# A change to a kernel

A Trainium2 kernel in Tile for eight cores. Each change is traced through the code before it is run; then its result is given, and at the end why.

## The inputs

From the reference program:

~~~python
D_MODEL = 1024
BATCH = 1
SEQ = 1024
DEPTH = 1
N_META = 16
CHUNK = 64
GDN_HEADS = 8
GDN_DK = 128
GDN_DV = 128
RET_HEADS = 8
RET_DK = 128
RET_DV = 128
CONV_K = 4
D_FF = 2816
ROPE_BASE = 10000.0
EPS = 1e-6
GDN_QK = GDN_HEADS * GDN_DK
GDN_V = GDN_HEADS * GDN_DV
GDN_CONV = 2 * GDN_QK + GDN_V
RET_QK = RET_HEADS * RET_DK
RET_V = RET_HEADS * RET_DV
PROJ_SIZES = (GDN_CONV, GDN_V, GDN_HEADS, GDN_HEADS, RET_QK, RET_QK, RET_V, RET_V, D_MODEL, D_MODEL)
D_PROJ = sum(PROJ_SIZES)
kernel_name = "hybrid_gdn_retention_macaron_layer"
_drawn_inputs = setup_float32
def setup_float32(seed: int = 0) -> dict:
    key = jax.random.key(0)
    ks = jax.random.split(key, 20)
    f32 = jnp.float32
    nrm = lambda k, shape, scale: jax.random.normal(k, shape, f32) * scale
    gain = lambda k, shape: 1.0 + 0.02 * jax.random.normal(k, shape, f32)
    dt = jnp.exp(jax.random.uniform(ks[8], (DEPTH, GDN_HEADS), f32, math.log(1e-3), math.log(1e-1)))
    return {
        "x": nrm(ks[0], (BATCH, SEQ, D_MODEL), 1.0),
        "meta_tokens": nrm(ks[1], (N_META, D_MODEL), 1.0),
        "ffn1_norm": gain(ks[2], (DEPTH, D_MODEL)),
        "ffn1_w_in": nrm(ks[3], (DEPTH, D_MODEL, 2 * D_FF), D_MODEL ** -0.5),
        "ffn1_w_out": nrm(ks[4], (DEPTH, D_FF, D_MODEL), D_FF ** -0.5),
        "mix_norm": gain(ks[5], (DEPTH, D_MODEL)),
        "w_in": nrm(ks[6], (DEPTH, D_MODEL, D_PROJ), D_MODEL ** -0.5),
        "gdn_conv_w": nrm(ks[7], (DEPTH, CONV_K, GDN_CONV), CONV_K ** -0.5),
        "gdn_a_log": jnp.log(jax.random.uniform(ks[9], (DEPTH, GDN_HEADS), f32, 1.0, 16.0)),
        "gdn_dt_bias": dt + jnp.log(-jnp.expm1(-dt)),
        "gdn_out_norm": gain(ks[10], (DEPTH, GDN_DV)),
        "ret_out_norm": gain(ks[11], (DEPTH, RET_V)),
        "w_branch_gdn": nrm(ks[12], (DEPTH, GDN_V, D_MODEL), GDN_V ** -0.5),
        "w_branch_ret": nrm(ks[13], (DEPTH, RET_V, D_MODEL), RET_V ** -0.5),
        "w_out": nrm(ks[14], (DEPTH, D_MODEL, D_MODEL), D_MODEL ** -0.5),
        "ffn2_norm": gain(ks[15], (DEPTH, D_MODEL)),
        "ffn2_w_in": nrm(ks[16], (DEPTH, D_MODEL, 2 * D_FF), D_MODEL ** -0.5),
        "ffn2_w_out": nrm(ks[17], (DEPTH, D_FF, D_MODEL), D_FF ** -0.5),
        "final_norm": gain(ks[18], (D_MODEL,)),
    }
def setup_float32(seed=0):
    import zlib
    import numpy as np
    out = dict(_drawn_inputs(seed))
    spreads = {}
    factors = {'ffn1_norm': 5.529,
     'mix_norm': 3.383,
     'gdn_out_norm': 27.853,
     'ret_out_norm': 30.308,
     'ffn2_norm': 21.386,
     'final_norm': 8.453}
    for name, (base, spread) in spreads.items():
        noise = np.random.default_rng([zlib.crc32(name.encode()), seed]).standard_normal(out[name].shape)
        drawn = base * np.exp(spread * noise) if base else spread * noise
        out[name] = __import__('jax').numpy.asarray(drawn.astype(out[name].dtype))
    for name, factor in factors.items():
        out[name] = (out[name] * factor).astype(out[name].dtype)
    return out
def setup_inputs():
    return {k: jnp.asarray(v).astype(jnp.bfloat16) for k, v in setup_float32(0).items()}
~~~

## The kernel

This version passes the check below.

~~~python
from contextlib import ExitStack
import numpy as np
import ml_dtypes
import concourse.bass as bass
from concourse import mybir
from concourse.libnrt import ArmIdentity
from concourse.replica_groups import get_dma_mask_from_physical
BF = mybir.dt.bfloat16
F32 = mybir.dt.float32
AF = mybir.ActivationFunctionType
ALU = mybir.AluOpType
P = 128
EPS = 1e-6
ALL = ("core_a", "core_b", "hbm")
GROUPS = [list(range(8))]
ARMS = {ArmIdentity(k, n=128).logical: ArmIdentity(k, n=128) for k in range(128)}
NPOS = 1152
PAD = 112
MEND = 93856
EARLY = 65536
def input_shard_spec():
    return {
        "x": (None, ("core_a", "core_b"), None),
        "meta_tokens": (("core_a", "core_b"), None),
        "ffn1_w_out": (None, "hbm", None),
        "gdn_a_log": (None, ALL),
        "gdn_dt_bias": (None, ALL),
        "ret_out_norm": (None, ALL),
    }
def route(arm, rank):
    to = ARMS[arm.logical - arm.logical % 8 + rank]
    return to.pa, get_dma_mask_from_physical(arm.pa.phys, to.pa.phys)
def bf(a):
    return np.asarray(a, dtype=np.float32).astype(ml_dtypes.bfloat16)
def const_blocks():
    i = np.arange(P)
    eye = np.eye(P, dtype=np.float32)
    rot = np.zeros((P, P), np.float32)
    rot[i[1::2], i[0::2]] = -1.0
    rot[i[0::2], i[1::2]] = 1.0
    m_le = (i[:, None] <= i[None, :]).astype(np.float32)
    hide_gt = np.where(i[:, None] > i[None, :], -30000.0, 0.0)
    hide_ge = np.where(i[None, :] >= i[:, None], 30000.0, 0.0)
    levels = []
    for b in (1, 2, 4, 8, 16, 32, 64):
        blk = i // (2 * b)
        hi = (i // b) % 2
        levels.append(((blk[:, None] == blk[None, :]) & (hi[:, None] == 1) & (hi[None, :] == 0)).astype(np.float32))
    up1 = levels[0].T.copy()
    parts = [np.ones((P, P)), rot, m_le, hide_gt, hide_ge, 2.0 * eye, -up1, -levels[0]] + [-v for v in levels[1:]]
    f = [eye, m_le]
    return bf(eye), bf(np.concatenate(parts, 1)), np.concatenate(f, 1).astype(np.float32)
def rope_tables():
    inv = 1.0 / (10000.0 ** np.linspace(0.0, 1.0, 64))
    j = np.arange(1040, dtype=np.float64)
    ang = np.repeat(inv, 2)[:, None] * j[None, :]
    cos, sin = np.cos(ang), np.sin(ang)
    out = np.zeros((8, P, 4, NPOS), np.float64)
    for h in range(8):
        lg = np.log1p(-(2.0 ** (-5.0 - h)))
        up = np.exp(lg * (j - 520.0))
        dn = np.exp(-lg * (j - 520.0)) * P**-0.5
        for n, t in enumerate((cos * up, sin * up, cos * dn, sin * dn)):
            out[h, :, n, PAD:] = t
    return bf(out.reshape(8 * P, 4 * NPOS))
def kernel(tc, ins, outs):
    with tc.manual_schedule():
        build(tc, ins, outs)
def build(tc, ins, outs):
    nc = tc.nc
    V, S, G, T = nc.vector, nc.scalar, nc.gpsimd, nc.tensor
    out = outs[0]
    def mm(o, lhsT, rhs, st, sp):
        T.matmul(o, lhsT=lhsT, rhs=rhs, start=st, stop=sp)
    def dma(o, i):
        nc.sync.dma_start(out=o, in_=i)
    def sdma(o, i):
        nc.scalar.dma_start(out=o, in_=i)
    def tt(o, a, b, op):
        V.tensor_tensor(out=o, in0=a, in1=b, op=op)
    eye_np, cb_np, cf_np = const_blocks()
    eye_d = nc.inline_tensor(eye_np)
    cb_d = nc.inline_tensor(cb_np)
    cf_d = nc.inline_tensor(cf_np)
    rope_d = nc.inline_tensor(rope_tables())
    es = ExitStack()
    keep = es.enter_context(tc.sbuf_pool(name="keep", bufs=1))
    arena = es.enter_context(tc.sbuf_pool(name="arena", bufs=1))
    tmp = es.enter_context(tc.sbuf_pool(name="tmp", bufs=2))
    ps = es.enter_context(tc.psum_pool(name="ps", bufs=7))
    psS = es.enter_context(tc.psum_pool(name="psS", bufs=1))
    def bank(shape, dt=F32):
        return ps.tile(shape, dt, name="bank", tag="bank")
    def reg(start):
        pos = [start]
        def al(name, shape, dt=BF, at=None):
            n = int(np.prod(shape[1:])) * (2 if dt == BF else 4)
            n = (n + 31) // 32 * 32
            o = pos[0] if at is None else at
            t = arena.tile(shape, dt, name=name, offset=o)
            if at is None:
                pos[0] += n
            al.at[name] = o
            return t
        al.pos = pos
        al.at = {}
        return al
    eyet = keep.tile([P, P], BF, name="eyet")
    cb = keep.tile([P, 14, P], BF, name="cb")
    cf = keep.tile([P, 2, P], F32, name="cf")
    eye = eyet[:]
    ones, rotm, mle, hgt, hge, eye2, nup1, nlo1 = (cb[:, n, :] for n in range(8))
    nlvl = [None] + [cb[:, 8 + n, :] for n in range(6)]
    eyef, trif = cf[:, 0, :], cf[:, 1, :]
    nall = keep.tile([P, 8, 8 * 130], BF, name="nall")
    rv = keep.tile([P, 8, 130], BF, name="rv")
    send = keep.tile([P, 8, 130], BF, name="send")
    hown = keep.tile([P, 8, 130], F32, name="hown")
    n2T = keep.tile([P, 8, 130], BF, name="n2T")
    tga = keep.tile([P, 16, P], BF, name="tga")
    ysA = keep.tile([P, 8, P], BF, name="ysA")
    ysB = keep.tile([P, 8, P], BF, name="ysB")
    yrA = keep.tile([P, 8, P], BF, name="yrA")
    yrB = keep.tile([P, 8, P], BF, name="yrB")
    vecr = keep.tile([8, P], BF, name="vecr")
    vecs = keep.tile([18, P], BF, name="vecs")
    vecc = keep.tile([12, P], BF, name="vecc")
    vec = keep.tile([P, 38], F32, name="vec")
    w1, wm, w2 = vec[:, 0:8], vec[:, 8:16], vec[:, 16:24]
    gnw, rnw = vec[:, 24:25], vec[:, 25:26]
    eps = keep.tile([P, 1], F32, name="eps")
    eps4 = keep.tile([P, 1], F32, name="eps4")
    sml = keep.tile([P, 4], F32, name="sml")
    smlb = keep.tile([P, 2], BF, name="smlb")
    xss = keep.tile([P, 4], F32, name="xss")
    A0 = reg(0)
    wg = A0("wg", [P, 8, 1408])
    wu = A0("wu", [P, 8, 1408])
    wo1 = A0("wo1", [P, 11, 1024])
    xin = A0("xin", [P, 2, 1024])
    xmt = A0("xmt", [4, 1024])
    xsc = A0("xsc", [P, 2, 1024])
    xms = A0("xms", [4, 1024])
    n1T = A0("n1T", [P, 8, 260])
    act1 = A0("act1", [P, 11, 260])
    assert A0.pos[0] <= MEND, A0.pos
    Gr = reg(MEND)
    wgb = Gr("wgb", [P, 8, 1024])
    wga = Gr("wga", [P, 8, 1024])
    wh = Gr("wh", [P, 8, 1026])
    WHO = Gr.at["wh"]
    S.preload_act_table_set("natural_log_exp_and_others")
    pid = nc.sync.partition_id()
    hs = pid % 2
    dma(xin[:, 0, :], ins["x"][0, bass.ds(hs * 128, 128), :])
    dma(xin[:, 1, :], ins["x"][0, bass.ds((1 - hs) * 128, 128), :])
    dma(xmt[0:2, :], ins["meta_tokens"][bass.ds(hs * 2, 2), :])
    dma(xmt[2:4, :], ins["meta_tokens"][bass.ds((1 - hs) * 2, 2), :])
    sdma(vecr[:], ins["ffn1_norm"][0].rearrange("(k p) -> k p", p=P))
    sdma(eyet[:], eye_d[:, :])
    wrm = keep.tile([P, 512], BF, name="wrm")
    V.memset(wrm[:], 0.0)
    pwm = psS.tile([P, 512], F32, name="pwm", tag="sps0")
    for n in range(16):
        mm(pwm[:], wrm[:, 0:P], wrm[:], True, True)
    V.memset(eps[:], EPS)
    V.memset(eps4[:], 4 * EPS)
    win1 = ins["ffn1_w_in"][0].rearrange("(k p) f -> p k f", p=P)
    def ldw1(f0, f1):
        dma(wg[:, :, f0:f1], win1[:, :, bass.ds(hs * 1408 + f0, f1 - f0)])
        dma(wu[:, :, f0:f1], win1[:, :, bass.ds(hs * 1408 + 2816 + f0, f1 - f0)])
    ldw1(0, 256)
    ldw1(256, 640)
    ldw1(640, 1024)
    ldw1(1024, 1408)
    wo1_d = ins["ffn1_w_out"][0].rearrange("(k p) f -> p k f", p=P)
    for q in range(4):
        if q == 3:
            dma(cb[:], cb_d[:, :].rearrange("p (n q) -> p n q", q=P))
        dma(wo1[:, :, 256 * q : 256 * q + 256], wo1_d[:, :, 256 * q : 256 * q + 256])
    for n, nm in enumerate(("mix_norm", "ffn2_norm")):
        dma(vecs[8 * n : 8 * n + 8, :], ins[nm][0].rearrange("(k p) -> k p", p=P))
    dma(vecs[16:17, :], ins["gdn_out_norm"][:, :])
    dma(vecs[17:18, :], ins["ret_out_norm"][:, :])
    for n in range(3):
        dma(vecc[4 * n : 4 * n + 4, :], ins["gdn_conv_w"][0, :, bass.ds(pid * 128 + 1024 * n, 128)])
    dma(smlb[:, 0:1], ins["gdn_a_log"][0:1, 0:1].to_broadcast([P, 1]))
    dma(smlb[:, 1:2], ins["gdn_dt_bias"][0:1, 0:1].to_broadcast([P, 1]))
    dma(cf[:], cf_d[:, :].rearrange("p (n q) -> p n q", q=P))
    winm = ins["w_in"][0].rearrange("(k p) f -> p k f", p=P)
    def ldgate(w, c):
        for q in range(2):
            dma(w[:, :, 512 * q : 512 * q + 512], winm[:, :, c + 512 * q : c + 512 * q + 512])
    def ldwh(*cols):
        for c0, off in cols:
            dma(wh[:, :, c0 : c0 + 128], winm[:, :, bass.ds(pid * 128 + off, 128)])
    junk = act1[:].rearrange("p f n -> p (f n)")
    sq0, sq1 = junk[:, 0:1024], junk[:, 1024:2048]
    V.memset(xss[:], 1.0)
    S.activation(sq0, xin[:, 0, :], AF.Square, accum_out=xss[:, 0:1])
    V.scalar_tensor_tensor(out=sq1, in0=xin[:, 1, :], scalar=1.0, in1=xin[:, 1, :], op0=ALU.mult, op1=ALU.mult, accum_out=xss[:, 1:2])
    S.activation(junk[0:4, 0:1024], xmt[:], AF.Square, accum_out=xss[0:4, 2:3])
    S.activation(xss[:], xss[:], AF.Ln, bias=eps[:], scale=1.0 / 1024)
    S.activation(xss[:], xss[:], AF.Exp, scale=-0.5)
    S.preload_act_table_set("silu_and_others")
    V.tensor_scalar(out=xms[:], in0=xmt[:], scalar1=xss[0:4, 2:3], scalar2=None, op0=ALU.mult)
    for s in range(2):
        V.tensor_scalar(out=xsc[:, s, :], in0=xin[:, s, :], scalar1=xss[:, s : s + 1], scalar2=None, op0=ALU.mult)
    pv = bank([P, 8], BF)
    T.transpose(pv[:], vecr[:], eye[:8, :8])
    V.tensor_copy(vec[:, 0:8], pv[:])
    for k in range(8):
        ks = slice(k * P, (k + 1) * P)
        pt = bank([P, 260], BF)
        T.transpose(pt[:, 0:P], xsc[:, 0, ks], eye)
        T.transpose(pt[:, P : P + 4], xms[:, ks], eye[:4, :4])
        T.transpose(pt[:, P + 4 :], xsc[:, 1, ks], eye)
        if k % 2:
            V.tensor_scalar(out=n1T[:, k, :], in0=pt[:], scalar1=w1[:, k : k + 1], scalar2=None, op0=ALU.mult)
        else:
            S.activation(n1T[:, k, :], pt[:], AF.Copy, scale=w1[:, k : k + 1])
    for f in range(11):
        pg = bank([P, 260])
        pu = bank([P, 260])
        for k in range(8):
            mm(pg[:], wg[:, k, f * P : f * P + P], n1T[:, k, :], k == 0, k == 7)
        for k in range(8):
            mm(pu[:], wu[:, k, f * P : f * P + P], n1T[:, k, :], k == 0, k == 7)
        sg = tmp.tile([P, 260], BF, name="sg1", tag="sg1")
        S.activation(sg[:], pg[:], AF.Silu)
        tt(act1[:, f, :], sg[:], pu[:], ALU.mult)
    S.preload_act_table_set("natural_log_exp_and_others")
    for d in range(8):
        pd = bank([P, 130])
        for f in range(11):
            mm(pd[:], wo1[:, f, d * P : d * P + P], act1[:, f, 130:260], f == 0, f == 10)
        if d % 2:
            V.tensor_copy(send[:, d, :], pd[:])
        else:
            S.copy(send[:, d, :], pd[:])
    cm = tc.collective(replica_groups=GROUPS, shared_outs=[rv[:], nall[:], yrA[:], yrB[:]], sems=6)
    cc = es.enter_context(cm)
    s_pair, s_ag, s_ya, s_yb, s_o0, s_o1 = cc.sems
    for arm in tc.SwitchCoreId([mybir.EngineType.Pool], n=128):
        pa, mask = route(arm, (arm.logical % 8) ^ 1)
        cc.remote_dma(rv[:].rearrange("p k f -> p (k f)"), send[:].rearrange("p k f -> p (k f)"), remote_sem=s_pair, pid=pa.pnc, routing_id=pa.rid, dma_engine_mask=mask)
    cc.wait_inc(s_pair, 16, acquire=[rv[:]])
    G.memset(wgb[0:1, 0, 0:8], 0.0)
    ldgate(wgb, 9232)
    ldwh((128, 1024))
    dma(wh[:, :, 640:641], winm[:, :, bass.ds(pid + 4096, 1)])
    dma(wh[:, :, 641:642], winm[:, :, bass.ds(pid + 4104, 1)])
    class Norm:
        def __init__(self, src, n, dst, wcol, epst, hw):
            self.src, self.n, self.dst, self.wcol, self.epst, self.hw = src, n, dst, wcol, epst, hw
            self.pss = psS.tile([P, n], F32, name=f"pss{n}", tag="sps0")
            self.wait = []
        def feed(self, k):
            row = self.src[:, k, 0 : self.n]
            sq = tmp.tile([P, self.n], BF, name="sq", tag="sq", bufs=3)
            S.activation(sq[:], row, AF.Square)
            if k < 3:
                S.activation(self.hw[:, k, 0 : self.n], row, AF.Copy, scale=self.wcol[:, k : k + 1])
            self.wait.append((k, sq))
        def reduce(self):
            k, sq = self.wait.pop(0)
            mm(self.pss[:], ones, sq[:], k == 0, k == 7)
        def finish(self):
            while self.wait:
                self.reduce()
            rs = tmp.tile([P, self.n], F32, name="rs", tag="rs", bufs=1)
            S.activation(rs[:], self.pss[:], AF.Ln, bias=self.epst[:], scale=1.0 / 1024)
            S.activation(rs[:], rs[:], AF.Exp, scale=-0.5)
            for k in range(3):
                G.tensor_tensor(out=self.dst[:, k, 0 : self.n], in0=self.hw[:, k, 0 : self.n], in1=rs[:], op=ALU.mult)
            for k in range(3, 8):
                V.scalar_tensor_tensor(out=self.dst[:, k, 0 : self.n], in0=self.src[:, k, 0 : self.n], scalar=self.wcol[:, k : k + 1], in1=rs[:], op0=ALU.mult, op1=ALU.mult)
    hwt = tmp.tile([P, 3, 130], F32, name="hwt", bufs=1)
    pv = bank([P, 18], BF)
    T.transpose(pv[:], vecs[:], eye[:18, :18])
    pc = bank([P, 12], BF)
    T.transpose(pc[:], vecc[:], eye[:12, :12])
    V.tensor_copy(vec[:, 8:26], pv[:])
    V.tensor_copy(vec[:, 26:38], pc[:])
    nrm = Norm(hown, 130, n2T, wm, eps4, hwt)
    for d in range(8):
        pd = bank([P, 130])
        for f in range(11):
            mm(pd[:], wo1[:, f, d * P : d * P + P], act1[:, f, 0:130], f == 0, f == 10)
            if f == 0:
                mm(pd[:, 0:P], xin[:, 0, d * P : d * P + P], eye2, False, False)
                mm(pd[:, P:130], xmt[0:2, d * P : d * P + P], eye2[:2, :2], False, False)
        tt(hown[:, d, 0:P], pd[:, 0:P], rv[:, d, 2:130], ALU.add)
        tt(hown[:, d, P:130], pd[:, P:130], rv[:, d, 0:2], ALU.add)
        nrm.feed(d)
        if d > 1:
            nrm.reduce()
    nrm.finish()
    inc = cc.remote_dma_broadcast_einops(nall[:], n2T[:].rearrange("p k f -> p (k f)"), remote_sem=s_ag, repeat="R p f -> S p R f")
    G.memset(wh[0:1, 0, 642:650], 0.0)
    ldwh((642, 3072), (770, 7184), (898, 6160), (256, 2048), (512, 5136))
    nal = nall[:].rearrange("p r (k f) -> p r k f", k=8)
    V.tensor_copy(sml[:, 0:2], smlb[:])
    S.activation(sml[:, 2:3], sml[:, 0:1], AF.Exp)
    S.preload_act_table_set("silu_and_others")
    C9 = [P, 9, P]
    M = reg(0)
    kT, vT = (M(f"cT{n}", [P, NPOS]) for n in (1, 2))
    D2 = M("D2", C9)
    rqr = M("rqr", [P, 2, NPOS])
    rkt = M("rkt", C9)
    scT = M("scT", C9)
    Sr = M("Sr", [P, 8, P])
    qT = M("cT0", [P, NPOS])
    zr = M("zr", [P, 9, 256])
    rvt = M("rvt", C9)
    D1 = M("D1", C9)
    Am = M("Am", C9)
    M.pos[0] += 2304
    Um = M("Um", C9)
    QK = M("QK", C9)
    X = M("X", C9)
    Y = M("Y", C9)
    Qb = [M(f"Qb{n}", C9) for n in range(3)]
    vk = M("vk", [P, 9, 256])
    kd = M("kd", C9)
    EI = M("EI", [P, 8, P])
    yb = M("yb", [P, 8, P])
    ba = M("ba", [P, 2, 9], F32)
    sm = M("sm", [P, 24, 9], F32)
    assert M.pos[0] <= EARLY, M.pos
    E = reg(EARLY)
    raw = E("raw", [P, 3, 1044])
    diag = E("diag", [P, 12, P])
    nmt = E("nmt", [P, 8, P])
    rqk = E("rqk", [P, 2, NPOS])
    tab = E("tab", [P, 4, NPOS])
    assert E.pos[0] <= MEND, E.pos
    G.memset(nmt[:], 0.0)
    G.memset(raw[:, :, 0:4], 0.0)
    for t in (kT, vT, qT):
        G.memset(t[:, 0:PAD], 0.0)
    G.memset(rqk[:, :, 0:PAD], 0.0)
    for n in (4, 5, 6, 7, 8, 9, 10, 11, 0, 1, 2, 3):
        G.tensor_scalar(out=diag[:, n, :], in0=eye, scalar1=vec[:, 26 + n : 27 + n], scalar2=None, op0=ALU.mult)
    dma(tab[:], rope_d[bass.ds(pid * 128, 128), :].rearrange("p (n q) -> p n q", n=4))
    ldwh((384, 4112), (0, 0))
    ldgate(wga, 8208)
    def gate(w, pg, e, d):
        for k in range(8):
            mm(pg[:, e, :], w[:, k, d * P : d * P + P], n2T[:, k, 0:P], k == 0, k == 7)
    for q in range(2):
        pg = bank([P, 4, P])
        for e in range(4):
            gate(wgb, pg, e, 4 * q + e)
        S.activation(tga[:, 8 + 4 * q : 12 + 4 * q, :], pg[:], AF.Tanh, scale=0.5)
    cc.wait_inc(s_ag, inc, acquire=[nall[:]])
    Bx = reg(MEND)
    wbr = Bx("wbr", [P, 8, 1024])
    dma(wbr[:], ins["w_branch_ret"][0].rearrange("(k p) f -> p k f", p=P))
    V.tensor_copy(nmt[:, :, PAD:].rearrange("p k (r t) -> p k r t", t=2), nal[:, :, :, 128:130].rearrange("p r k t -> p k r t"))
    def proj(col, dst, base, part):
        if part < 2:
            pp = bank([P, 4, P])
            for k in range(8):
                mm(pp[:], wh[:, k, col : col + P], nal[:, 4 * part : 4 * part + 4, k, 0:P], k == 0, k == 7)
            j0 = base + 16 + 512 * part
            src, o = pp[:].rearrange("p a b -> p (a b)"), dst[:, j0 : j0 + 512]
        else:
            pp = bank([P, 16])
            for k in range(8):
                mm(pp[:], wh[:, k, col : col + P], nmt[:, k, PAD:], k == 0, k == 7)
            src, o = pp[:], dst[:, base : base + 16]
        def evac(eng):
            if eng is S:
                S.copy(o, src)
            else:
                V.tensor_copy(o, src)
        return evac
    def conv(n):
        for j0, w in ((0, 16), (16, 512), (528, 512)):
            pc = bank([P, w])
            for i in range(4):
                mm(pc[:], diag[:, 4 * n + i, :], raw[:, n, 1 + j0 + i : 1 + j0 + i + w], i == 0, i == 3)
            S.activation((qT, kT, vT)[n][:, PAD + j0 : PAD + j0 + w], pc[:], AF.Silu)
    rmn = tmp.tile([P, 9], F32, name="rmn", bufs=1)
    def zpass(c):
        pz = bank([P, 386])
        for k in range(8):
            lw = nmt[:, k, :] if c == 0 else nal[:, c - 1, k, 0:P]
            mm(pz[:], lw, wh[:, k, 640:1026], k == 0, k == 7)
        V.tensor_copy(ba[:, :, c], pz[:, 0:2])
        if c > 0:
            S.activation(zr[:, c, :], pz[:, 2:258], AF.Silu)
        jk = tmp.tile([P, P], BF, name="jk", tag="jk")
        S.activation(jk[:], pz[:, 258:386], AF.Copy, scale=1.0 / P, accum_out=rmn[:, c : c + 1])
        V.tensor_scalar(out=rvt[:, c, :], in0=pz[:, 258:386], scalar1=rmn[:, c : c + 1], scalar2=None, op0=ALU.subtract)
    def sc(n):
        return sm[:, n, :]
    (BETA, GG, L, GC, GL, NGL, HM, EG, SQ, KW, KD, EGL, T0, T1, MS, FA, S0, S1, S2, S3, V0, V1) = range(22)
    def colsq(t, eng):
        sqt = tmp.tile([P, NPOS], BF, name="sqt", tag="sqt", bufs=1)
        eng.tensor_tensor(out=sqt[:], in0=t[:], in1=t[:], op=ALU.mult)
        return sqt
    def colsum(sqt, o):
        pq = bank([P, 9])
        for c in range(9):
            mm(pq[:, c : c + 1], sqt[:, c * P : c * P + P], ones[:, 0:1], True, True)
        V.tensor_copy(sc(o), pq[:])
    for part in (2, 0, 1):
        proj(128, raw[:, 1, :], 4, part)(V)
    zpass(1)
    zpass(2)
    conv(1)
    for c in (3, 4):
        zpass(c)
    ksq = colsq(kT, V)
    for c in (5, 6, 7, 8):
        zpass(c)
    S.preload_act_table_set("natural_log_exp_and_others")
    colsum(ksq, L)
    zpass(0)
    evv = [proj(256, raw[:, 2, :], 4, 2), proj(256, raw[:, 2, :], 4, 0)]
    V.tensor_scalar(out=sc(S0), in0=ba[:, 0, :], scalar1=-1.0, scalar2=None, op0=ALU.mult)
    V.tensor_scalar(out=sc(S1), in0=ba[:, 1, :], scalar1=sml[:, 1:2], scalar2=None, op0=ALU.add)
    s01, s23, v01 = sm[:, S0 : S1 + 1, :], sm[:, S2 : S3 + 1, :], sm[:, V0 : V1 + 1, :]
    V.scalar_tensor_tensor(out=s23, in0=s01, scalar=-1.0, in1=s01, op0=ALU.mult, op1=ALU.min)
    S.activation(sc(L), sc(L), AF.Ln, bias=eps[:])
    S.activation(s23, s23, AF.Exp)
    S.activation(s23, s23, AF.Ln, bias=1.0)
    V.scalar_tensor_tensor(out=v01, in0=s01, scalar=0.0, in1=s23, op0=ALU.max, op1=ALU.add)
    V.tensor_scalar(out=sc(GG), in0=sc(V1), scalar1=sml[:, 2:3], scalar2=-1.0, op0=ALU.mult, op1=ALU.mult)
    V.tensor_scalar(out=sc(L), in0=sc(L), scalar1=-0.5, scalar2=None, op0=ALU.mult)
    S.activation(sc(BETA), sc(V0), AF.Exp, scale=-1.0)
    evv[0](S)
    evv[1](S)
    pG = bank([P, 9])
    mm(pG[:], trif, sc(GG), True, True)
    V.tensor_copy(sc(GC), pG[:])
    tt(sc(HM), sc(GC), sc(L), ALU.subtract)
    tt(sc(GL), sc(GC), sc(L), ALU.add)
    tt(sc(NGL), sc(L), sc(GC), ALU.subtract)
    def b3(t, n):
        return t.unsqueeze(1).to_broadcast([P, n, P])
    def d1mat(c0):
        r1 = bank([P, 3, P])
        for e in range(3):
            c = c0 + e
            mm(r1[:, e, :], sm[:, HM, c : c + 1].to_broadcast([P, P]), eyef, True, False)
            mm(r1[:, e, :], eye, hge, False, True)
        for e in range(3):
            c = c0 + e
            S.activation(D1[:, c, :], r1[:, e, :], AF.Exp, bias=sm[:, GL, c : c + 1], scale=-1.0)
    def d2mat(c0):
        r2 = bank([P, 3, P])
        for e in range(3):
            c = c0 + e
            mm(r2[:, e, :], sm[:, GC, c : c + 1].to_broadcast([P, P]), eyef, True, False)
            mm(r2[:, e, :], eye, hgt, False, True)
        for e in range(3):
            c = c0 + e
            S.activation(D2[:, c, :], r2[:, e, :], AF.Exp, bias=sm[:, NGL, c : c + 1])
        V.tensor_copy(sm[:, EGL, c0 : c0 + 3], r2[:, :, 127])
    def amat(c0):
        pgm = bank([P, 3, P])
        for e in range(3):
            kc = kT[:, (c0 + e) * P : (c0 + e + 1) * P]
            mm(pgm[:, e, :], kc, kc, True, True)
        for e in range(3):
            c = c0 + e
            V.scalar_tensor_tensor(out=Am[:, c, :], in0=pgm[:, e, :], scalar=sm[:, BETA, c : c + 1], in1=D1[:, c, :], op0=ALU.mult, op1=ALU.mult)
    def umat(c0):
        pu = bank([P, 3, P], BF)
        for e in range(3):
            T.transpose(pu[:, e, :], Am[:, c0 + e, :], eye)
        cs = slice(c0, c0 + 3)
        S.copy(Um[:, cs, :], pu[:])
        tt(X[:, cs, :], pu[:], b3(nup1, 3), ALU.mult)
    def ymat(c0):
        cs = slice(c0, c0 + 3)
        tt(Y[:, cs, :], Am[:, cs, :], b3(nlo1, 3), ALU.mult)
        tt(Y[:, cs, :], Y[:, cs, :], b3(eye, 3), ALU.add)
    for q in range(3):
        G.memset(Qb[q][:], 0.0)
    ev1 = proj(256, raw[:, 2, :], 4, 1)
    d1mat(0)
    d1mat(3)
    d1mat(6)
    amat(0)
    ymat(0)
    amat(3)
    ymat(3)
    umat(0)
    d2mat(0)
    amat(6)
    ymat(6)
    umat(3)
    d2mat(3)
    umat(6)
    d2mat(6)
    tt(X[:], X[:], b3(eye, 9), ALU.add)
    evq = [proj(512, rqk[:, 1, :], PAD, 2)]
    ev1(S)
    evq[0](V)
    evq.append(proj(512, rqk[:, 1, :], PAD, 0))
    S.activation(sc(EG), sc(GC), AF.Exp)
    S.activation(sc(KW), sc(GL), AF.Exp)
    tt(sc(KD), sc(EGL), sc(NGL), ALU.add)
    S.activation(sc(KD), sc(KD), AF.Exp)
    S.activation(sc(EGL), sc(EGL), AF.Exp)
    S.preload_act_table_set("silu_and_others")
    evq[1](S)
    tt(sc(KW), sc(KW), sc(BETA), ALU.mult)
    for c in range(8):
        G.tensor_scalar(out=EI[:, c, :], in0=eye, scalar1=sm[:, EGL, c : c + 1], scalar2=None, op0=ALU.mult)
    def bcn(n, c0, w):
        return sm[:, n, c0 : c0 + w].unsqueeze(2).to_broadcast([P, w, P])
    def ktok(c0, w):
        pk = bank([P, w, P], BF)
        for e in range(w):
            T.transpose(pk[:, e, :], kT[:, (c0 + e) * P : (c0 + e + 1) * P], eye)
        tt(vk[:, c0 : c0 + w, P:], pk[:], bcn(KW, c0, w), ALU.mult)
        tt(kd[:, c0 : c0 + w, :], pk[:], bcn(KD, c0, w), ALU.mult)
    def vtok(c0, w):
        pk = bank([P, w, P], BF)
        for e in range(w):
            T.transpose(pk[:, e, :], vT[:, (c0 + e) * P : (c0 + e + 1) * P], eye)
        tt(vk[:, c0 : c0 + w, 0:P], pk[:], bcn(BETA, c0, w), ALU.mult)
    def qkm(c0):
        pqk = bank([P, 4, P])
        for e in range(4):
            c = c0 + e
            mm(pqk[:, e, :], kT[:, c * P : c * P + P], qT[:, c * P : c * P + P], True, True)
        tt(QK[:, c0 : c0 + 4, :], pqk[:], D2[:, c0 : c0 + 4, :], ALU.mult)
    rparts = ((0, 512), (512, 1024), (1024, 1152))
    rab = {}
    def rmul(n, i):
        c0, c1 = rparts[i]
        w = c1 - c0
        bb = tmp.tile([P, 512], BF, name="rb", tag="rb", bufs=6)
        tt(bb[:, 0:w], rqk[:, n, c0:c1], tab[:, 2 * n + 1, c0:c1], ALU.mult)
        G.tensor_tensor(out=rqk[:, n, c0:c1], in0=rqk[:, n, c0:c1], in1=tab[:, 2 * n, c0:c1], op=ALU.mult)
        rab[n, i] = bb
    def rrot(n, i):
        c0, c1 = rparts[i]
        w = c1 - c0
        bb = rab[n, i]
        pr = bank([P, w])
        mm(pr[:], rotm, bb[:, 0:w], True, False)
        mm(pr[:], eye, rqk[:, n, c0:c1], False, True)
        S.copy(rqr[:, n, c0:c1], pr[:])
    def rkeys(c0):
        pt = bank([P, 3, P], BF)
        for e in range(3):
            c = c0 + e
            T.transpose(pt[:, e, :], rqr[:, 1, c * P : c * P + P], eye)
        S.copy(rkt[:, c0 : c0 + 3, :], pt[:])
    def rsc(c0):
        psc = bank([P, 4, P])
        for e in range(4):
            c = c0 + e
            mm(psc[:, e, :], rqr[:, 1, c * P : c * P + P], rqr[:, 0, c * P : c * P + P], True, True)
        tt(scT[:, c0 : c0 + 4, :], psc[:], b3(mle, 4), ALU.mult)
    def rsum(c0):
        pkv = bank([P, 4, P])
        for e in range(4):
            c = c0 + e
            for j in range(c):
                mm(pkv[:, e, :], rkt[:, j, :], rvt[:, j, :], j == 0, j == c - 1)
        S.copy(Sr[:, c0 - 1 : c0 + 3, :], pkv[:])
    rvar = tmp.tile([P, 8], F32, name="rvar", bufs=1)
    rbs = tmp.tile([P, 8], F32, name="rbs", bufs=1)
    rpo = {}
    def rout(c0):
        po = rpo[c0] = bank([P, 4, P])
        for e in range(4):
            c = c0 + e
            mm(po[:, e, :], rqr[:, 0, c * P : c * P + P], Sr[:, c - 1, :], True, False)
            mm(po[:, e, :], scT[:, c, :], rvt[:, c, :], False, True)
    def rstat(c0):
        po = rpo[c0]
        for e in range(4):
            jk = tmp.tile([P, P], BF, name="jk", tag="jk")
            S.activation(jk[:], po[:, e, :], AF.Square, accum_out=rvar[:, c0 - 1 + e : c0 + e])
        cs = slice(c0 - 1, c0 + 3)
        S.activation(rbs[:, cs], rvar[:, cs], AF.Ln, bias=eps[:], scale=1.0 / P)
        S.activation(rbs[:, cs], rbs[:, cs], AF.Exp, scale=-0.5)
    def rgate(c0):
        for e in range(4):
            c = c0 + e
            V.scalar_tensor_tensor(out=yb[:, c - 1, :], in0=rpo[c0][:, e, :], scalar=rbs[:, c - 1 : c], in1=zr[:, c, P:], op0=ALU.mult, op1=ALU.mult)
    def rfin(c0):
        pt = bank([P, 4, P], BF)
        for e in range(4):
            T.transpose(pt[:, e, :], yb[:, c0 - 1 + e, :], eye)
        S.activation(ysB[:, c0 - 1 : c0 + 3, :], pt[:], AF.Copy, scale=rnw)
    def run(*fs):
        return lambda: [f() for f in fs]
    def pj(col, dst, base, part):
        return lambda: proj(col, dst, base, part)(S)
    raw0, rk_, rq_ = raw[:, 0, :], rqk[:, 1, :], rqk[:, 0, :]
    qs = []
    def qsq():
        colsum(qs[0], SQ)
        S.activation(sc(SQ), sc(SQ), AF.Ln, bias=eps[:])
        S.activation(sc(SQ), sc(SQ), AF.Exp, scale=-0.5)
    fill = [
        pj(512, rk_, PAD, 1),
        lambda: conv(2),
        run(pj(384, rq_, PAD, 2), pj(384, rq_, PAD, 0), lambda: rmul(1, 0)),
        run(pj(384, rq_, PAD, 1), lambda: rmul(1, 1), lambda: rmul(1, 2)),
        run(pj(0, raw0, 4, 2), pj(0, raw0, 4, 0), lambda: ktok(0, 5)),
        run(pj(0, raw0, 4, 1), lambda: rmul(0, 0), lambda: ktok(5, 4)),
        run(lambda: rrot(1, 0), lambda: rrot(1, 1), lambda: rrot(1, 2), lambda: rmul(0, 1), lambda: rmul(0, 2)),
        run(lambda: conv(0), lambda: S.preload_act_table_set("natural_log_exp_and_others"), lambda: qs.append(colsq(qT, G))),
        run(lambda: rkeys(0), lambda: rkeys(3), lambda: rkeys(6), lambda: rrot(0, 0), lambda: rrot(0, 1), lambda: rrot(0, 2), lambda: vtok(0, 5)),
        run(lambda: rsum(1), lambda: rsum(5), lambda: vtok(5, 4)),
        run(lambda: rsc(1), lambda: rsc(5), lambda: qkm(1)),
        qsq,
    ]
    fill.reverse()
    for li in range(1, 7):
        b = 1 << li
        Q = Qb[li % 3]
        def half(t, h, c0, n):
            return t[:, c0 : c0 + n, :].rearrange("p c (g h w) -> p c g h w", h=2, w=b)[:, :, :, h, :]
        def half1(t, h, c):
            return t[:, c, :].rearrange("p (g h w) -> p g h w", h=2, w=b)[:, :, h, :]
        msk = nlvl[li].rearrange("p (g h w) -> p g h w", h=2, w=b)[:, :, 0, :]
        grp = ((0, 5), (5, 4))
        for c0, n in grp:
            pQ = bank([P, n, 64])
            for e in range(n):
                mm(pQ[:, e, :], Um[:, c0 + e, :], half1(Y, 0, c0 + e), True, True)
            tt(half(Q, 0, c0, n), pQ[:].rearrange("p c (g w) -> p c g w", w=b), msk.unsqueeze(1).to_broadcast([P, n, 64 // b, b]), ALU.mult)
        fill.pop()()
        for c0, n in grp:
            pX = bank([P, n, 64])
            for e in range(n):
                mm(pX[:, e, :], eye, half1(X, 1, c0 + e), True, False)
                mm(pX[:, e, :], Q[:, c0 + e, :], half1(X, 1, c0 + e), False, True)
            if li < 6:
                pY = bank([P, n, 64])
                for e in range(n):
                    mm(pY[:, e, :], X[:, c0 + e, :], half1(Q, 0, c0 + e), True, True)
            S.copy(half(X, 1, c0, n), pX[:].rearrange("p c (g w) -> p c g w", w=b))
            if li < 6:
                tt(half(Y, 0, c0, n), half(Y, 0, c0, n), pY[:].rearrange("p c (g w) -> p c g w", w=b), ALU.add)
        if li <= 3:
            G.memset(Q[:], 0.0)
        fill.pop()()
    w2t = [None] * 11
    win2 = ins["ffn2_w_in"][0].rearrange("(k p) f -> p k f", p=P)
    def ldw2(n, t):
        w2t[n] = t
        for s in range(2):
            dma(t[:, :, s, :], win2[:, :, 2816 * s + 256 * n : 2816 * s + 256 * n + 256])
    Wx = reg(WHO)
    wou = Wx("wou", [P, 8, 1024])
    dma(wou[:], ins["w_out"][0].rearrange("(k p) f -> p k f", p=P))
    wbg = arena.tile([P, 8, 1024], BF, name="wbg", offset=EARLY)
    dma(wbg[:], ins["w_branch_gdn"][0].rearrange("(k p) f -> p k f", p=P))
    ldw2(0, arena.tile([P, 8, 2, 256], BF, name="w2_0", offset=EARLY + 16384))
    nw = nall[:].rearrange("p r f -> p (r f)")
    uw = M("uw", [P, 9, 256], at=M.at["Am"])
    wT = M("wT", C9, at=M.at["Qb0"] + 4096)
    MT = M("MT", C9, at=M.at["D1"])
    Sg = M("Sg", C9, at=M.at["Y"])
    vn = M("vn", [P, 8, P], at=M.at["Um"])
    ya = M("ya", [P, 8, P], at=M.at["X"])
    oA = M("oA", [P, 8, P], F32, at=M.at["Qb0"])
    sps = [None]
    def uwc(c0, n):
        pw = bank([P, n, 256])
        for e in range(n):
            mm(pw[:, e, :], X[:, c0 + e, :], vk[:, c0 + e, :], True, True)
        S.copy(uw[:, c0 : c0 + n, :], pw[:])
    def mtc(c0, n):
        pm = bank([P, n, P])
        for e in range(n):
            mm(pm[:, e, :], uw[:, c0 + e, P:], kd[:, c0 + e, :], True, True)
        tt(MT[:, c0 : c0 + n, :], EI[:, c0 : c0 + n, :], pm[:], ALU.subtract)
    def wtc(c0):
        pt = bank([P, 4, P])
        for e in range(4):
            mm(pt[:, e, :], vk[:, c0 + e, P:], X[:, c0 + e, :], True, True)
        S.copy(wT[:, c0 : c0 + 4, :], pt[:])
    def chain(t):
        if t % 4 == 0:
            sps[0] = psS.tile([P, 4, P], F32, name="sps", tag="sps0")
        dst = sps[0][:, t % 4, :]
        mm(dst, kd[:, t, :], uw[:, t, 0:P], True, t == 0)
        if t > 0:
            mm(dst, MT[:, t, :], Sg[:, t, :], False, True)
        V.tensor_copy(Sg[:, t + 1, :], dst)
    def gvn(c0):
        pw = bank([P, 4, P])
        for e in range(4):
            mm(pw[:, e, :], wT[:, c0 + e, :], Sg[:, c0 + e, :], True, True)
        tt(vn[:, c0 - 1 : c0 + 3, :], uw[:, c0 : c0 + 4, 0:P], pw[:], ALU.subtract)
    def gqs(c0):
        pi = bank([P, 4, P])
        for e in range(4):
            c = c0 + e
            mm(pi[:, e, :], qT[:, c * P : c * P + P], Sg[:, c, :], True, True)
        for e in range(4):
            S.activation(oA[:, c0 - 1 + e, :], pi[:, e, :], AF.Copy, scale=sm[:, EG, c0 + e : c0 + e + 1])
    def gqk(c0):
        po = bank([P, 4, P])
        for e in range(4):
            c = c0 + e
            mm(po[:, e, :], QK[:, c, :], vn[:, c - 1, :], True, True)
        oA4 = oA[:, c0 - 1 : c0 + 3, :]
        tt(oA4, oA4, po[:], ALU.add)
    def gsq(c0):
        cs = slice(c0, c0 + 4)
        for e in (1, 0, 3, 2):
            sq = tmp.tile([P, P], BF, name="sqo", tag="sqo", bufs=4)
            row, acc = oA[:, c0 - 1 + e, :], sm[:, MS, c0 + e : c0 + e + 1]
            if e % 2:
                V.scalar_tensor_tensor(out=sq[:], in0=row, scalar=1.0, in1=row, op0=ALU.mult, op1=ALU.mult, accum_out=acc)
            else:
                S.activation(sq[:], row, AF.Square, accum_out=acc)
        tt(sm[:, T0, cs], sm[:, T0, cs], sm[:, MS, cs], ALU.mult)
        S.activation(sm[:, T1, cs], sm[:, T0, cs], AF.Ln, bias=eps[:], scale=1.0 / (P * P))
        S.activation(sm[:, T1, cs], sm[:, T1, cs], AF.Exp, scale=-0.5)
    def gya(c0):
        cs = slice(c0, c0 + 4)
        V.scalar_tensor_tensor(out=sm[:, FA, cs], in0=sm[:, T1, cs], scalar=P**-0.5, in1=sm[:, SQ, cs], op0=ALU.mult, op1=ALU.mult)
        for e in range(4):
            c = c0 + e
            V.scalar_tensor_tensor(out=ya[:, c - 1, :], in0=oA[:, c - 1, :], scalar=sm[:, FA, c : c + 1], in1=zr[:, c, 0:P], op0=ALU.mult, op1=ALU.mult)
    def gtr(c0):
        pt = bank([P, 4, P], BF)
        for e in range(4):
            T.transpose(pt[:, e, :], ya[:, c0 - 1 + e, :], eye)
        S.activation(ysA[:, c0 - 1 : c0 + 3, :], pt[:], AF.Copy, scale=gnw)
    gpg = []
    gstep = [0]
    def ga(n):
        for _ in range(n):
            i = gstep[0]
            if i == 32:
                return
            if i % 16 == 0:
                gpg.append(bank([P, 4, P]))
            d = i // 4
            for k in range(2 * (i % 4), 2 * (i % 4) + 2):
                mm(gpg[-1][:, d % 4, :], wga[:, k, d * P : d * P + P], n2T[:, k, 0:P], k == 0, k == 7)
            gstep[0] = i + 1
    uwc(0, 2)
    uwc(2, 2)
    rout(1)
    rstat(1)
    qkm(5)
    tt(sm[:, T0, :], sm[:, SQ, :], sm[:, SQ, :], ALU.mult)
    rgate(1)
    mtc(1, 3)
    uwc(4, 2)
    uwc(6, 2)
    chain(0)
    rout(5)
    rstat(5)
    rfin(1)
    chain(1)
    ga(1)
    mtc(4, 4)
    for n in (1, 2):
        ldw2(n, arena.tile([P, 8, 2, 256], BF, name=f"w2_{n}", offset=8192 * (n - 1)))
    chain(2)
    ga(1)
    wtc(1)
    chain(3)
    ga(2)
    uwc(8, 1)
    chain(4)
    gvn(1)
    ga(1)
    chain(5)
    gqs(1)
    rgate(5)
    wtc(5)
    chain(6)
    gqk(1)
    rfin(5)
    gsq(1)
    chain(7)
    inc = cc.remote_dma_broadcast_einops(yrB[:], ysB[:], remote_sem=s_yb, rearrange="R p S f -> S p R f")
    ga(2)
    gvn(5)
    gqs(5)
    ga(4)
    gqk(5)
    gsq(5)
    gya(1)
    ga(6)
    gtr(1)
    ga(12)
    gya(5)
    ga(32)
    gtr(5)
    incA = cc.remote_dma_broadcast_einops(yrA[:], ysA[:], remote_sem=s_ya, rearrange="R p S f -> S p R f")
    cc.wait_inc(s_yb, inc, acquire=[yrB[:]])
    m2 = tmp.tile([P, 8, P], F32, name="m2", bufs=1)
    def bret(q):
        pb_ = bank([P, 4, P])
        for e in range(4):
            d = 4 * q + e
            for r in range(8):
                mm(pb_[:, e, :], wbr[:, r, d * P : d * P + P], yrB[:, r, :], r == 0, r == 7)
        V.scalar_tensor_tensor(out=m2[:, 4 * q : 4 * q + 4, :], in0=tga[:, 8 + 4 * q : 12 + 4 * q, :], scalar=1.0, in1=pb_[:], op0=ALU.add, op1=ALU.mult)
    bret(0)
    S.preload_act_table_set("silu_and_others")
    for q in range(2):
        S.activation(tga[:, 4 * q : 4 * q + 4, :], gpg[q][:], AF.Tanh, scale=0.5)
    S.preload_act_table_set("natural_log_exp_and_others")
    bret(1)
    cc.wait_inc(s_ya, incA, acquire=[yrA[:]])
    for n, o in ((3, MEND + 16384), (4, MEND + 24576), (5, 16384), (6, 24576), (7, 32768), (8, 40960)):
        w = arena.tile([P, 8, 2, 256], BF, name=f"w2_{n}", offset=o)
        if n == 3:
            G.memset(w[0:1, 0, 0, 0:8], 0.0)
        ldw2(n, w)
    wo2_d = ins["ffn2_w_out"][0].rearrange("(k p) f -> p k f", p=P)
    wo2 = []
    def ldwo2(n, tile3):
        f = len(wo2)
        dma(tile3, wo2_d[:, f : f + n, :])
        wo2.extend(tile3[:, e, :] for e in range(n))
    h2 = hown
    n3T = n2T
    h2b = ysA
    mrg = ysB
    for q in range(4):
        pa_ = bank([P, 2, P])
        for e in range(2):
            d = 2 * q + e
            for r in range(8):
                mm(pa_[:, e, :], wbg[:, r, d * P : d * P + P], yrA[:, r, :], r == 0, r == 7)
        ds = slice(2 * q, 2 * q + 2)
        m1 = tmp.tile([P, 2, P], F32, name="m1", tag="rb", bufs=6)
        V.scalar_tensor_tensor(out=m1[:], in0=tga[:, ds, :], scalar=1.0, in1=pa_[:], op0=ALU.add, op1=ALU.mult)
        tt(mrg[:, ds, :], m1[:], m2[:, ds, :], ALU.add)
    for n in (9, 10):
        ldw2(n, arena.tile([P, 8, 2, 256], BF, name=f"w2_{n}", offset=EARLY + 8192 * (n - 9)))
    for nm, n, o in (("wo2a", 8, 49152), ("wo2b", 8, MEND), ("wo2c", 1, EARLY + 24576)):
        ldwo2(n, arena.tile([P, n, 1024], BF, name=nm, offset=o)[:])
    ldwo2(1, rv[:].rearrange("p k n -> p (k n)")[:, 0:1024].unsqueeze(1))
    fnb = send[:].rearrange("p k n -> p (k n)")[:, 0:1024]
    dma(fnb, ins["final_norm"].rearrange("(a b) -> a b", a=1).to_broadcast([P, 1024]))
    pss = psS.tile([P, P], F32, name="pss3", tag="sps0")
    sqs = []
    for q in range(4):
        po = bank([P, 2, P])
        for e in range(2):
            d = 2 * q + e
            for m in range(8):
                mm(po[:, e, :], wou[:, m, d * P : d * P + P], mrg[:, m, :], m == 0, m == 7)
        ds = slice(2 * q, 2 * q + 2)
        tt(h2[:, ds, 0:P], hown[:, ds, 0:P], po[:], ALU.add)
        for d in (2 * q, 2 * q + 1):
            V.tensor_scalar(out=n3T[:, d, 0:P], in0=h2[:, d, 0:P], scalar1=w2[:, d : d + 1], scalar2=None, op0=ALU.mult)
        sq = tmp.tile([P, 2, P], BF, name="sq3", tag="sq3", bufs=4)
        S.activation(sq[:], h2[:, ds, 0:P], AF.Square)
        sqs.append(sq)
    rs3 = tmp.tile([P, P], F32, name="rs3", bufs=1)
    def rowfac():
        for d in range(8):
            mm(pss[:], ones, sqs[d // 2][:, d % 2, :], d == 0, d == 7)
        S.activation(rs3[:], pss[:], AF.Ln, bias=eps4[:], scale=1.0 / 1024)
        S.activation(rs3[:], rs3[:], AF.Exp, scale=-0.5)
        S.preload_act_table_set("silu_and_others")
    ldwo2(4, arena.tile([P, 4, 1024], BF, name="wo2d", offset=WHO + 7680)[:])
    act2 = arena.tile([P, 22, P], BF, name="act2", offset=WHO)
    of = arena.tile([P, 1024], BF, name="of", offset=WHO + 5632)
    for n in range(11):
        pg = bank([P, 4, P])
        for s in range(2):
            for e in range(2):
                for k in range(8):
                    mm(pg[:, 2 * s + e, :], w2t[n][:, k, s, e * P : e * P + P], n3T[:, k, 0:P], k == 0, k == 7)
        if n == 0:
            rowfac()
        gu = tmp.tile([P, 4, P], BF, name="gu", tag="rb", bufs=6)
        tt(gu[:], pg[:], b3(rs3[:], 4), ALU.mult)
        sg = tmp.tile([P, 2, P], BF, name="sg2", tag="sg2")
        S.activation(sg[:], gu[:, 0:2, :], AF.Silu)
        tt(act2[:, 2 * n : 2 * n + 2, :], sg[:], gu[:, 2:4, :], ALU.mult)
    S.copy(h2b[:], h2[:, :, 0:P])
    S.preload_act_table_set("natural_log_exp_and_others")
    pf = [psS.tile([P, 512], F32, name="pf0", tag="sps0"), bank([P, 512])]
    ss = tmp.tile([P, 4], F32, name="ss", bufs=1)
    def ffo(hf, f):
        mm(pf[hf][:], act2[:, f, :], wo2[f][:, 512 * hf : 512 * hf + 512], f == 0, f == 21)
        if f == 0:
            for e in range(4):
                mm(pf[hf][:, e * P : e * P + P], h2b[:, 4 * hf + e, :], eye, False, False)
    for f in range(16):
        ffo(0, f)
        ffo(1, f)
    for hf in range(2):
        for f in range(16, 22):
            ffo(hf, f)
        sq = tmp.tile([P, 512], BF, name="sqf", tag="rb", bufs=6)
        S.activation(sq[:], pf[hf][:], AF.Square, accum_out=ss[:, hf : hf + 1])
    tt(ss[:, 2:3], ss[:, 0:1], ss[:, 1:2], ALU.add)
    S.activation(ss[:, 3:4], ss[:, 2:3], AF.Ln, bias=eps4[:], scale=1.0 / 1024)
    S.activation(ss[:, 3:4], ss[:, 3:4], AF.Exp, scale=-0.5)
    evs = [nw[:, 4096 * hf : 4096 * hf + 4096].rearrange("p (r f) -> p r f", r=8) for hf in range(2)]
    incs = []
    for hf in range(2):
        V.scalar_tensor_tensor(out=of[:, 512 * hf : 512 * hf + 512], in0=pf[hf][:], scalar=ss[:, 3:4], in1=fnb[:, 512 * hf : 512 * hf + 512], op0=ALU.mult, op1=ALU.mult)
        incs.append(cc.remote_dma_broadcast_einops(evs[hf], of[:, 512 * hf : 512 * hf + 512], remote_sem=(s_o0, s_o1)[hf], repeat="R p f -> S p R f"))
    ov = out[0].rearrange("(r p) f -> p r f", p=P)
    for hf in range(2):
        cc.wait_inc((s_o0, s_o1)[hf], incs[hf], acquire=[evs[hf]])
        for r in range(0, 8, 4):
            dma(ov[:, r : r + 4, 512 * hf : 512 * hf + 512], evs[hf][:, r : r + 4, :])
    es.close()
~~~

## The check

Each version is built for the chip and then run in the instruction-level simulator with its race detector on. The run must end, and the outputs must be finite and agree with the reference within bounds. A version can fail by a data race, a semaphore race, a deadlock, NaN or inf, wrong values, a read of memory that it has not written, or a refusal by the build. The simulator fills memory that was never written with NaN and refuses most reads of bytes that still belong to an earlier tile. Tile gives a tile its slot at its first write; tiles of one tag take their slots in the order in which the code first writes them, while other ready work may be reordered; a deadlock over slots is found when the kernel is built.

## Change 1, to the kernel above

~~~diff
--- before.py
+++ after.py
@@ -311,14 +311,15 @@
     rkt = M("rkt", C9)
     scT = M("scT", C9)
     Sr = M("Sr", [P, 8, P])
-    qT = M("cT0", [P, NPOS])
-    zr = M("zr", [P, 9, 256])
     rvt = M("rvt", C9)
     D1 = M("D1", C9)
     Am = M("Am", C9)
     M.pos[0] += 2304
     Um = M("Um", C9)
+    qT = M("cT0", [P, NPOS])
     QK = M("QK", C9)
+    assert M.pos[0] >= 32768
+    zr = M("zr", [P, 9, 256])
     X = M("X", C9)
     Y = M("Y", C9)
     Qb = [M(f"Qb{n}", C9) for n in range(3)]
@@ -585,9 +586,9 @@
         cs = slice(c0 - 1, c0 + 3)
         S.activation(rbs[:, cs], rvar[:, cs], AF.Ln, bias=eps[:], scale=1.0 / P)
         S.activation(rbs[:, cs], rbs[:, cs], AF.Exp, scale=-0.5)
-    def rgate(c0):
-        for e in range(4):
-            c = c0 + e
+    def rgate(c):
+        c0, e = (1, c - 1) if c < 5 else (5, c - 5)
+        if True:
             V.scalar_tensor_tensor(out=yb[:, c - 1, :], in0=rpo[c0][:, e, :], scalar=rbs[:, c - 1 : c], in1=zr[:, c, P:], op0=ALU.mult, op1=ALU.mult)
     def rfin(c0):
         pt = bank([P, 4, P], BF)
@@ -616,7 +617,7 @@
         run(lambda: rkeys(0), lambda: rkeys(3), lambda: rkeys(6), lambda: rrot(0, 0), lambda: rrot(0, 1), lambda: rrot(0, 2), lambda: vtok(0, 5)),
         run(lambda: rsum(1), lambda: rsum(5), lambda: vtok(5, 4)),
         run(lambda: rsc(1), lambda: rsc(5), lambda: qkm(1)),
-        qsq,
+        lambda: None,
     ]
     fill.reverse()
     for li in range(1, 7):
@@ -748,54 +749,63 @@
             for k in range(2 * (i % 4), 2 * (i % 4) + 2):
                 mm(gpg[-1][:, d % 4, :], wga[:, k, d * P : d * P + P], n2T[:, k, 0:P], k == 0, k == 7)
             gstep[0] = i + 1
-    uwc(0, 2)
-    uwc(2, 2)
+    for c in (0, 2, 4, 6):
+        uwc(c, 2)
     rout(1)
+    qkm(5)
+    mtc(1, 3)
+    ga(1)
+    chain(0)
     rstat(1)
-    qkm(5)
-    tt(sm[:, T0, :], sm[:, SQ, :], sm[:, SQ, :], ALU.mult)
-    rgate(1)
-    mtc(1, 3)
-    uwc(4, 2)
-    uwc(6, 2)
-    chain(0)
+    ga(2)
+    chain(1)
     rout(5)
-    rstat(5)
-    rfin(1)
-    chain(1)
-    ga(1)
     mtc(4, 4)
     for n in (1, 2):
         ldw2(n, arena.tile([P, 8, 2, 256], BF, name=f"w2_{n}", offset=8192 * (n - 1)))
+    wtc(1)
+    uwc(8, 1)
     chain(2)
-    ga(1)
-    wtc(1)
+    rgate(1)
+    ga(2)
+    rstat(5)
     chain(3)
+    rgate(2)
     ga(2)
-    uwc(8, 1)
     chain(4)
     gvn(1)
-    ga(1)
+    gqs(1)
     chain(5)
-    gqs(1)
-    rgate(5)
+    rgate(3)
+    gqk(1)
     wtc(5)
+    ga(2)
     chain(6)
-    gqk(1)
-    rfin(5)
-    gsq(1)
+    rgate(4)
+    rfin(1)
+    ga(2)
     chain(7)
-    inc = cc.remote_dma_broadcast_einops(yrB[:], ysB[:], remote_sem=s_yb, rearrange="R p S f -> S p R f")
-    ga(2)
+    qsq()
     gvn(5)
     gqs(5)
+    rgate(5)
+    rgate(6)
+    ga(2)
+    for n in (3, 4):
+        ldw2(n, arena.tile([P, 8, 2, 256], BF, name=f"w2_{n}", offset=16384 + 8192 * (n - 3)))
+    gqk(5)
+    rgate(7)
+    rgate(8)
+    ga(2)
+    rfin(5)
+    inc = cc.remote_dma_broadcast_einops(yrB[:], ysB[:], remote_sem=s_yb, rearrange="R p S f -> S p R f")
+    tt(sm[:, T0, :], sm[:, SQ, :], sm[:, SQ, :], ALU.mult)
+    gsq(1)
+    gsq(5)
+    ga(6)
+    gya(1)
     ga(4)
-    gqk(5)
-    gsq(5)
-    gya(1)
-    ga(6)
     gtr(1)
-    ga(12)
     gya(5)
     ga(32)
     gtr(5)
@@ -816,9 +826,9 @@
     S.preload_act_table_set("natural_log_exp_and_others")
     bret(1)
     cc.wait_inc(s_ya, incA, acquire=[yrA[:]])
-    for n, o in ((3, MEND + 16384), (4, MEND + 24576), (5, 16384), (6, 24576), (7, 32768), (8, 40960)):
+    for n, o in ((5, MEND + 16384), (6, MEND + 24576), (7, 32768), (8, 40960)):
         w = arena.tile([P, 8, 2, 256], BF, name=f"w2_{n}", offset=o)
-        if n == 3:
+        if n == 5:
             G.memset(w[0:1, 0, 0, 0:8], 0.0)
         ldw2(n, w)
     wo2_d = ins["ffn2_w_out"][0].rearrange("(k p) f -> p k f", p=P)
@@ -907,13 +917,20 @@
     S.activation(ss[:, 3:4], ss[:, 2:3], AF.Ln, bias=eps4[:], scale=1.0 / 1024)
     S.activation(ss[:, 3:4], ss[:, 3:4], AF.Exp, scale=-0.5)
     evs = [nw[:, 4096 * hf : 4096 * hf + 4096].rearrange("p (r f) -> p r f", r=8) for hf in range(2)]
-    incs = []
     for hf in range(2):
         V.scalar_tensor_tensor(out=of[:, 512 * hf : 512 * hf + 512], in0=pf[hf][:], scalar=ss[:, 3:4], in1=fnb[:, 512 * hf : 512 * hf + 512], op0=ALU.mult, op1=ALU.mult)
-        incs.append(cc.remote_dma_broadcast_einops(evs[hf], of[:, 512 * hf : 512 * hf + 512], remote_sem=(s_o0, s_o1)[hf], repeat="R p f -> S p R f"))
+        for arm in tc.SwitchCoreId([mybir.EngineType.Pool], n=128):
+            me = arm.logical % 8
+            pa, mask = route(arm, 0)
+            cc.remote_dma(evs[hf][:, me, :], of[:, 512 * hf : 512 * hf + 512], remote_sem=(s_o0, s_o1)[hf], pid=pa.pnc, routing_id=pa.rid, dma_engine_mask=mask)
+    for arm in tc.SwitchCoreId([mybir.EngineType.Pool], n=128):
+        if arm.logical % 8 == 0:
+            arrivals = sum(bin(route(ARMS[arm.logical + r], 0)[1]).count("1") for r in range(8))
+            for hf in range(2):
+                cc.wait_inc((s_o0, s_o1)[hf], arrivals, acquire=[evs[hf]])
     ov = out[0].rearrange("(r p) f -> p r f", p=P)
-    for hf in range(2):
-        cc.wait_inc((s_o0, s_o1)[hf], incs[hf], acquire=[evs[hf]])
-        for r in range(0, 8, 4):
-            dma(ov[:, r : r + 4, 512 * hf : 512 * hf + 512], evs[hf][:, r : r + 4, :])
+    with tc.If(pid == 0):
+        for hf in range(2):
+            for r in range(0, 8, 4):
+                dma(ov[:, r : r + 4, 512 * hf : 512 * hf + 512], evs[hf][:, r : r + 4, :])
     es.close()
~~~

### Trace

1. The diff, hunk by hunk.
 - Arena `M`: `qT` moves behind `Um`, `zr` behind `QK`, and an assert is added.
 - `rgate` takes one chunk instead of four.
 - The last `fill` entry becomes a no-op, so `qsq` leaves the level loop.
 - The chain section is reordered. `rgate(1..8)`, `qsq()` and `ldw2` for 3 and 4 at bytes 16384 and 24576 are placed there.
 - The late `w2` loads become 5 to 8.
 - The output broadcast becomes a `remote_dma` to rank 0 on `s_o0` and `s_o1`, with a computed wait and stores under `tc.If(pid == 0)`.

2. Arena bytes. A C9 tile is 2304 bytes and `Sr` ends at 18176. Then `rvt` is 18176, `D1` 20480, `Am` 22784, the gap 25088, `Um` 27392, `qT` 29696, `QK` 32000 to 34304. The assert compares 34304 with 32768 and holds. `zr` runs from 34304 to 38912, so `X` stays at 38912 and everything after it is unmoved. The alias `uw` (4608 bytes) fills 22784 to 27392, exactly `Am` plus the gap. `MT` takes `D1`, and `vn` takes 27392 to 29440 inside `Um`. No two live tiles collide through the move.

3. Do `w2_1` and `w2_2` (0 to 16384) meet a live tile? They cover `kT`, `vT`, `D2`, `rqr`, `rkt`, `scT` and 256 bytes of `Sr`. The last readers are `qkm(5)` and `rout(5)`, both written above the load. Closed.

4. Do `w2_3` and `w2_4` (16384 to 32768) meet one? They cover `Sr`, `rvt`, `MT`, `uw`, `vn`, `qT` and the first 768 bytes of `QK`. `chain(7)`, `gvn(5)` and `gqs(5)` stand above the load. `gqk(5)` stands below it: `mm(po[:, e, :], QK[:, c, :], vn[:, c - 1, :], True, True)` reads `vn` chunks 4 to 7, bytes 28416 to 29440, inside `w2_4`. Is stale or overwritten data read? Tile's release of a tile depends on all its accessors, `gqk(5)` included, and `w2_4` gets its bytes at its first write. The DMA on the sync queue must therefore wait for that release.

5. Could that wait form a cycle? `gqk(5)` needs `QK` from `qkm(5)`, `vn` from `gvn(5)` and `oA` from `gqs(5)`. None needs a sync DMA queued behind `w2_4`; the next sync loads are `w2_5` and later, consumed only in the second FFN. The sync queue stalls alone. No cycle is visible, although this load is the tightest new access in SBUF.

6. PSUM slots. The `bank` tag has seven slots. `rpo[1]` now lives until `rgate(4)`, `rpo[5]` until `rgate(8)`, and `gpg[0]` from the first `ga(1)`. The `ga` counts are 1, 3, 5, 7, 9, 11, 13, 15, so step 16 and `gpg[1]` come only in `ga(6)`, after `rgate(8)`. Three banks are held at most, leaving four for short-lived tiles. If slots rotated strictly, `uwc(8, 1)` could wait on `rgate(4)`. The earlier code holds `gpg[0]` across more than seven later allocations and passes, so strict rotation does not apply. Closed.

7. `rgate` indices. For c = 1, 4, 5, 8 the pair (c0, e) is (1, 0), (1, 3), (5, 0), (5, 3). `rbs[:, c - 1 : c]` is written by `rstat(1)` for columns 0 to 3 and `rstat(5)` for 4 to 7. `rstat(1)` precedes `rgate(1)`, and `rstat(5)` precedes `rgate(5)`. `rfin(1)` follows `rgate(4)` and `rfin(5)` follows `rgate(8)`, so every `yb` chunk is written before its transpose. `ysB` is then complete before its broadcast.

8. `qsq` moved. It reads `qs[0]`, made by `colsq(qT, G)` in the eighth fill entry; tag `sqt` has one buffer and no later allocation. `SQ` is first read by `tt(sm[:, T0, :], sm[:, SQ, :], ...)`, now below `qsq()`. `gsq(1)` and `gsq(5)` follow that line, and `gya` needs `T1` and `SQ`, both ready. `Ln` and `Exp` run under the set preloaded in the same eighth fill entry, and no preload of another set intervenes. Closed.

9. Chain operands. `uwc(0..6, 2)` gives `uw` chunks 0 to 7, so `mtc(1, 3)`, `mtc(4, 4)` and `chain(0..7)` read written data. `uwc(8, 1)` precedes `gvn(5)`, and `wtc(5)` precedes it too. `gvn(1)` needs `Sg` 1 to 4, written by `chain(0..3)`; `gvn(5)` needs `Sg` 5 to 8, the last from `chain(7)`. Everything holds.

10. Later `w2` loads. `w2_5` and `w2_6` lie on `wga` (MEND + 16384 to MEND + 32768), whose last reader is `ga(32)`; the `n == 5` memset carries over the Pool gating of the old first load. `w2_7` and `w2_8` keep their bytes. `w2t` gets indices 0 to 10 once each.

11. Final exchange. Each core writes `evs[hf][:, me, :]` on rank 0, so the eight destinations are disjoint. A sender reaches this after it holds rank 0's `yrA` data, which rank 0 sent after its projections had read `nall`. Separate semaphores serve the two halves, so one half cannot meet the other's wait.

12. Is `arrivals` the right count? It adds the set bits of the same eight masks that senders pass. If every mask has 16 bits the total is 128, which agrees with the existing `cc.wait_inc(s_pair, 16, ...)` for one transfer. The helper's masks are not printed, so only consistency can be confirmed. The Trainium skill's DMA page says a completion counts participating engines, which fits a popcount.

13. Do the stores run after arrival? `acquire=[evs[hf]]` in rank 0's arm orders the later sync reads. Other ranks take no wait and skip the stores by `tc.If(pid == 0)`. Their own `out` stays unwritten. Whether the check reads output from each core is not settled by the printed lines; before, all eight wrote the same full array. This leaves the largest residual doubt.

14. Weighing. No certain fault emerged. The riskiest new SBUF access is the `w2_4` load over `vn`, closed by the release depending on `mm(po[:, e, :], QK[:, c, :], vn[:, c - 1, :], True, True)`. The residual doubts are the rank-0-only output and the mask counts. The forecast is that the version passes.

Verdict before the run: it passes the check (chance of passing: 66 in 100).

### Result

The version passed the check.

## Why change 1 passed

A near version deadlocked:

~~~text
concourse.bass_interp.DeadlockException: Deadlock detected!
 Core 0 deadlocked waiting for Sem105 (collective_4_88), sem=96 is_ge 128 in instruction I-7864
 Core 0 deadlocked waiting for Sem97 (barrier_Pool_Activation_PE_DVE_SP_release), sem=0 is_ge 1 in instruction I-6571
~~~

From that version to this one:

~~~diff
--- before.py
+++ after.py
@@ -926,6 +926,7 @@
     for arm in tc.SwitchCoreId([mybir.EngineType.Pool], n=128):
         if arm.logical % 8 == 0:
+            arrivals = sum(bin(route(ARMS[arm.logical + r], 0)[1]).count("1") for r in range(8))
             for hf in range(2):
-                cc.wait_inc((s_o0, s_o1)[hf], 8 * 16, acquire=[evs[hf]])
+                cc.wait_inc((s_o0, s_o1)[hf], arrivals, acquire=[evs[hf]])
     ov = out[0].rearrange("(r p) f -> p r f", p=P)
     with tc.If(pid == 0):
~~~

The case turns on the count that rank 0 announces for `s_o0` and `s_o1`. Each sender passes `mask` from `route(arm, 0)`. Rank 0 adds the set bits of those same masks: `sum(bin(route(ARMS[arm.logical + r], 0)[1]).count("1") for r in range(8))`. In that arm `arm.logical % 8 == 0`, so `ARMS[arm.logical + r]` is the sender of rank r, and `route` leads it back to rank 0.

The near version announced `8 * 16` instead. Its message shows the semaphore at 96 against `is_ge 128`, so the eight transfers raise 96, and some mask must have fewer than 16 bits. Which routes are short is not printed; four masks of 16 and four of 8 would fit.

In this kernel `cc.wait_inc` executes nothing itself. The reads of `evs[hf]` that follow, and the end of the kernel, wait for the announced count, and nothing supplies the missing 32. The semaphore is likely `s_o0`, fifth in `cc.sems`; the stuck barrier release is likely a consequence. The rule, that the announced count must equal the increments that arrive, comes from code and message. The Trainium skill's DMA page says SWDGE posts on all 16 engines whatever the shape, but it states no count for a masked remote transfer.

On a chip. No chip run of this version is shown, and a pass in the simulator leaves that open.

The trace in hindsight. The forecast was right, and step 12 decided it: `arrivals` "adds the set bits of the same eight masks that senders pass". Step 12's "If every mask has 16 bits the total is 128" is conditional, and the condition fails: the near run reached 96. The one `s_pair` transfer, with its 16, covers on rank 0 only the route from rank 1 and tells nothing about the other seven. Step 12 rested on a helper that is not printed, and step 13 ranked the output of rank 0 alone above this count. The pass settles both doubts of step 14 for the check: the mask count is right, and output stored by rank 0 alone is accepted. The bytes of steps 2 to 4 and the `ga` counts of step 6 recount correctly.

To carry over. When a broadcast is replaced by masked `remote_dma` calls from several cores to one, check that the announced count is summed from the very masks the senders pass, since 16 per sender need not hold on every route.
